# A change to a kernel

A Trainium2 kernel in Tile for eight cores. Each change is traced through the code before it is run; then its result is given, and at the end why.

## The inputs

From the reference program:

~~~python
D_MODEL = 1024
BATCH = 1
SEQ = 1024
DEPTH = 1
HEAD_DIM = 64
MIX_WIDTH = D_MODEL
ATTN_WIDTH = MIX_WIDTH // 2
FOURIER_WIDTH = MIX_WIDTH - ATTN_WIDTH
N_FOURIER_GROUPS = FOURIER_WIDTH // HEAD_DIM
N_Q_HEADS = ATTN_WIDTH // HEAD_DIM
Q_PER_KV = 4
N_KV_HEADS = N_Q_HEADS // Q_PER_KV
KV_WIDTH = N_KV_HEADS * HEAD_DIM
IN_PROJ_WIDTH = FOURIER_WIDTH + ATTN_WIDTH + 2 * KV_WIDTH
WINDOW = 128
BLOCK = 128
N_BUCKETS = 32
MAX_DISTANCE = 128
N_EXPERTS = 16
CAPACITY_FACTOR = 2
D_EXPERT = 1024
N_ADA = 6
EPS = 1e-6
kernel_name = "hybrid_fourier_window_gqa_ec_moe_block"
_drawn_inputs = setup_float32
def setup_float32(seed: int = 0) -> dict:
    key = jax.random.key(0)
    ks = jax.random.split(key, 18)
    f32 = jnp.float32
    nrm = lambda k, shape, s: jax.random.normal(k, shape, f32) * s
    L, D = DEPTH, D_MODEL
    return {
        "x": nrm(ks[0], (BATCH, SEQ, D), 1.0),
        "c": nrm(ks[1], (BATCH, D), 1.0),
        "rel_bias": nrm(ks[2], (N_BUCKETS, N_Q_HEADS), 0.5),
        "w_ada": nrm(ks[3], (L, D, N_ADA * D), 0.5 * D ** -0.5),
        "b_ada": nrm(ks[4], (L, N_ADA * D), 0.02),
        "norm_mix_g": 1.0 + nrm(ks[5], (L, D), 0.02),
        "norm_ffn_g": 1.0 + nrm(ks[6], (L, D), 0.02),
        "w_in": nrm(ks[7], (L, D, IN_PROJ_WIDTH), D ** -0.5),
        "w_fourier": nrm(ks[8], (L, N_FOURIER_GROUPS, HEAD_DIM, HEAD_DIM), HEAD_DIM ** -0.5),
        "b_fourier": nrm(ks[9], (L, N_FOURIER_GROUPS, HEAD_DIM), 0.02),
        "q_norm_g": 1.0 + nrm(ks[10], (L, HEAD_DIM), 0.02),
        "k_norm_g": 1.0 + nrm(ks[11], (L, HEAD_DIM), 0.02),
        "sink": nrm(ks[12], (L, N_Q_HEADS), 1.0),
        "w_out": nrm(ks[13], (L, MIX_WIDTH, D), MIX_WIDTH ** -0.5),
        "w_router": nrm(ks[14], (L, D, N_EXPERTS), D ** -0.5),
        "w_gate": nrm(ks[15], (L, N_EXPERTS, D, D_EXPERT), D ** -0.5),
        "w_up": nrm(ks[16], (L, N_EXPERTS, D, D_EXPERT), D ** -0.5),
        "w_down": nrm(ks[17], (L, N_EXPERTS, D_EXPERT, D), D_EXPERT ** -0.5),
    }
def setup_float32(seed=0):
    import zlib
    import numpy as np
    out = dict(_drawn_inputs(seed))
    spreads = {}
    factors = {'rel_bias': 4.848,
     'b_ada': 3.583,
     'norm_mix_g': 8.0,
     'norm_ffn_g': 8.0,
     'b_fourier': 8.0,
     'q_norm_g': 8.0,
     'k_norm_g': 8.0,
     'sink': 8.0}
    for name, (base, spread) in spreads.items():
        noise = np.random.default_rng([zlib.crc32(name.encode()), seed]).standard_normal(out[name].shape)
        drawn = base * np.exp(spread * noise) if base else spread * noise
        out[name] = __import__('jax').numpy.asarray(drawn.astype(out[name].dtype))
    for name, factor in factors.items():
        out[name] = (out[name] * factor).astype(out[name].dtype)
    return out
def setup_inputs():
    return {k: jnp.asarray(v).astype(jnp.bfloat16) for k, v in setup_float32(0).items()}
~~~

## The kernel

This version passes the check below. Parts that the changes do not touch are left out, as marked.

~~~python
import numpy as np
from concourse import bass, mybir
from concourse.libnrt import PhysicalAddress, get_dma_mask_from_physical, logical_to_physical_core_id
A = mybir.AluOpType
AF = mybir.ActivationFunctionType
AX = mybir.AxisListType
BF = mybir.dt.bfloat16
F16 = mybir.dt.float16
F32 = mybir.dt.float32
ALL8 = ("core_a", "core_b", "hbm")
NEG = -1e30
EPS = 1e-6
SYNC = mybir.DependencyInfo(mybir.DependencyClass.Sync, mybir.DependencyReason.DATA)
I32 = mybir.dt.int32
U32 = mybir.dt.uint32
LANES = 8
GROUP = [list(range(8))]
def input_shard_spec():
    return {
        "w_gate": (None, ALL8, None, None),
        "w_up": (None, ALL8, None, None),
        "w_down": (None, ALL8, None, None),
    }
# ... lines 24 to 34 left out
    dc = np.zeros((128, 256), np.float16)
    for h in range(2):
        s = slice(64 * h, 64 * h + 64)
        dc[s, s] = np.cos(a6) / 8
# ... lines 39 to 52 left out
def kernel(tc, ins, outs):
# ... lines 54 to 60 left out
    scr = nc.dram_tensor("bias_rows", [8, 512], BF)
    xn_d = [nc.dram_tensor(f"xn_rows{h}", [1024, 512], F16) for h in range(2)]
    parts = [nc.dram_tensor(f"part_rows{c}", [1024, 256], BF) for c in range(4)]
    V, S, G, T, Y = nc.vector, nc.scalar, nc.gpsimd, nc.tensor, nc.sync
    def after(later, earlier):
        tc.add_manual_dep(later.ins, earlier.ins.name, SYNC, reason="keep the DMA engines free for an exchange")
        return later
    order = tc.manual_schedule(engines={mybir.EngineType.PE, mybir.EngineType.SP, mybir.EngineType.DVE, mybir.EngineType.Activation, mybir.EngineType.Pool})
    with tc.sbuf_pool(name="keep", bufs=1) as keep, tc.psum_pool(name="ps", bufs=4) as pp, \
            tc.psum_pool(name="pt", bufs=2) as ptt, tc.psum_pool(name="ph", bufs=2) as phh, order:
        def bank(dt=F32):
            return pp.tile([128, 512 if dt == F32 else 1024], dt, name="ps")
        def tbank(dt=F32):
            return ptt.tile([128, 512 if dt == F32 else 1024], dt, name="pt")
        def hbank(dt=F32):
            return phh.tile([128, 512 if dt == F32 else 1024], dt, name="ph")
        wg = [keep.tile([128, 8, 1024], BF, name=f"wg{e}") for e in range(2)]
        wu = [keep.tile([128, 8, 1024], BF, name="wu0"), None]
        xn_v = [t[:, :].rearrange("(r p) c -> p r c", p=128) for t in xn_d]
        x1 = keep.tile([128, 1024], F32, name="x1")
        g2b = keep.tile([128, 1024], F32, name="g2b")
        aff_r = keep.tile([128, 8, 3], F32, name="aff_r")
        modA_all = keep.tile([128, 8, 2], F32, name="modA_all")
        modB_all = keep.tile([128, 8, 4], F32, name="modB_all")
        u_all = keep.tile([128, 8, 512], F16, name="u_all")
        G2 = keep.tile([128, 8], F32, name="G2")
        mod16 = keep.tile([128, 32], F16, name="mod16")
        id16 = keep.tile([128, 128], F16, name="id16")
        idbf = keep.tile([128, 128], BF, name="idbf")
        id32 = keep.tile([128, 128], F32, name="id32")
        flip = keep.tile([128, 128], BF, name="flip")
        iota = keep.tile([128, 128], F16, name="iota")
        pidx = keep.tile([128, 1], F32, name="pidx")
        eps = keep.tile([128, 1], F32, name="eps")
        ones16 = keep.tile([128, 8], F16, name="ones16")
        half16 = keep.tile([128, 1], F16, name="half16")
        meta = keep.tile([128, 8, 2, 3], F16, name="meta")
        code = keep.tile([128, 8, 2], I32, name="code")
        modA = modA_all[:].rearrange("p r j -> p (r j)")
        modB = modB_all[:].rearrange("p r j -> p (r j)")
        def diag_like(t, pattern_step, base, op, cm):
            V.memset(t[:], 1.0)
            G.affine_select(out=t[:], in_=t[:], compare_op=op, fill=0.0, base=base,
                            pattern=[[pattern_step, 128]], channel_multiplier=cm)
        one_cm = tc.sbuf_pool(name="one", bufs=1)
        rot_cm = tc.sbuf_pool(name="rot", bufs=3)
        with tc.collective(replica_groups=GROUP, shared_outs=[modA_all[:], modB_all[:], u_all[:], aff_r[:]] + [t[:, :] for t in xn_d], sems=6) as cc, \
                one_cm as one, rot_cm as rot:
            w_in = ins["w_in"][0].rearrange("(k p) e -> p k e", p=128)
            win = one.tile([128, 8, 1280], BF, name="win")
            Y.dma_start(out=win[:, 0:2, 512:1024], in_=w_in[:, 0:2, 512:1024])
            c8 = one.tile([128, 8], BF, name="c8")
            S.dma_start(out=c8[:], in_=ins["c"][0].rearrange("(p k) -> p k", p=128))
            gmix = one.tile([32, 128], BF, name="gmix")
# ... lines 115 to 118 left out
            wadaA = one.tile([128, 8, 256], BF, name="wadaA")
            Y.dma_start(out=wadaA[:], in_=w_ada[:, :, bass.ds(pid * 256, 256)])
            badaA = one.tile([1, 256], BF, name="badaA")
            Y.dma_start(out=badaA[:], in_=ins["b_ada"][:, bass.ds(pid * 256, 256)])
            xt = one.tile([128, 3, 1024], BF, name="xt")
# ... lines 124 to 126 left out
            rb = one.tile([33, 8], BF, name="rb")
            V.memset(rb[32:33], NEG)
            S.dma_start(out=rb[0:32], in_=ins["rel_bias"][:, :])
            oh = one.tile([33, 512], F16, name="oh")
            S.dma_start(out=oh[:], in_=oh_d[:, :])
            small = one.tile([32, 128], BF, name="small")
            V.memset(small[:], 0.0)
            brow = one.tile([8, 512], BF, name="brow")
            diag_like(id16, -1, 0, A.is_equal, 1)
            diag_like(idbf, -1, 0, A.is_equal, 1)
            diag_like(flip, 1, -127, A.is_equal, 1)
            diag_like(id32, -1, 0, A.is_equal, 1)
            G.iota(iota[:], pattern=[[1, 128]], base=0, channel_multiplier=0, allow_small_or_imprecise_dtypes=True)
            G.iota(pidx[:], pattern=[[0, 1]], base=0, channel_multiplier=1, allow_small_or_imprecise_dtypes=True)
            V.memset(ones16[:], 1.0)
            V.memset(half16[:], 0.5)
            G.iota(code[:], pattern=[[-256, 8], [0, 2]], base=2046, channel_multiplier=-2)
            V.memset(eps[:], EPS)
            G.iota(meta[:, :, :, 0], pattern=[[128, 8], [0, 2]], base=0, channel_multiplier=1, allow_small_or_imprecise_dtypes=True)
            G.dma_start(out=small[8:16], in_=ins["norm_ffn_g"][0].rearrange("(k p) -> k p", p=128))
            G.dma_start(out=small[16:20], in_=ins["b_fourier"][0].rearrange("(k g) d -> k (g d)", g=2))
            for row, name in ((20, "q_norm_g"), (21, "k_norm_g")):
                G.dma_start(out=small[row:row + 1].rearrange("o (h c) -> o h c", h=2), in_=ins[name][:, :].unsqueeze(1).to_broadcast([1, 2, 64]))
            wf = one.tile([128, 4, 128], BF, name="wf")
            V.memset(wf[:], 0.0)
            def keep_warm(where, n=512):
                T.matmul(where[:, 0:n], lhsT=idbf[:], rhs=idbf[:].unsqueeze(1).to_broadcast([128, 4, 128])[:, 0:n // 128], start=True, stop=True)
            def rsqrt(dst, src, scale):
                S.activation(out=dst, in_=src, func=AF.Ln, scale=scale, bias=eps[:])
                S.activation(out=dst, in_=dst, func=AF.Exp, scale=-0.5)
            wps0 = tbank()
            for _ in range(6):
                keep_warm(wps0)
            ce = one.tile([128, 8], F32, name="ce")
            V.tensor_scalar(out=ce[:], in0=c8[:], scalar1=-1.0, scalar2=80.0, op0=A.mult, op1=A.min)
            S.activation(out=ce[:], in_=ce[:], func=AF.Exp)
            V.tensor_scalar_add(ce[:], ce[:], 1.0)
            V.reciprocal(ce[:], ce[:])
            ca = one.tile([128, 8], F16, name="ca")
            V.tensor_tensor(out=ca[:], in0=ce[:], in1=c8[:], op=A.mult)
            bps = tbank()
            T.matmul(bps[0:8, :], lhsT=rb[:], rhs=oh[:], start=True, stop=True)
            S.copy(brow[:], bps[0:8, :])
            Y.dma_start(out=scr[:, :], in_=brow[:])
            def modulate(w, b, n, me):
                mps = hbank()
                for k in range(8):
                    for j in range(n):
                        T.matmul(mps[:, j:j + 1], lhsT=w[:, k, j * 128:j * 128 + 128], rhs=ca[:, k:k + 1],
                                 start=(k == 0 and j == 0), stop=False, skip_group_check=True)
                for j in range(n):
                    T.matmul(mps[:, j:j + 1], lhsT=b[:, j * 128:j * 128 + 128], rhs=ones16[0:1, 0:1], start=False, stop=True, skip_group_check=True)
                return V.tensor_copy(me[:], mps[:, 0:n])
            modA_me = one.tile([128, 2], F32, name="modA_me")
            gate1 = modulate(wadaA, badaA, 2, modA_me)
            inc = cc.remote_dma_broadcast_einops(modA_all[:], modA_me[:], remote_sem=cc.sems[0], repeat="R p j -> S p R j")
            cc.wait_inc(cc.sems[0], inc, acquire=[modA_all[:]])
            for _ in range(3):
                keep_warm(wps0)
            xss = one.tile([128, 3], F32, name="xss")
            xrs = one.tile([128, 3], F32, name="xrs")
            dg = one.tile([128, 3, 128], F16, name="dg")
            hT = one.tile([128, 8, 384], F16, name="hT")
            G1 = one.tile([128, 8], F32, name="G1")
            def norm(t):
                junk = rot.tile([128, 1024], BF, name="junk")
                if t < 2:
                    S.activation(out=junk[:], in_=xt[:, t], func=AF.Square, accum_out=xss[:, t:t + 1])
                else:
                    V.scalar_tensor_tensor(out=junk[:], in0=xt[:, t], scalar=1.0, in1=xt[:, t], op0=A.mult, op1=A.mult, accum_out=xss[:, t:t + 1])
            def factor(t):
                rsqrt(xrs[:, t:t + 1], xss[:, t:t + 1], 1.0 / 1024)
            def diag(t):
                V.tensor_scalar(out=dg[:, t], in0=id16[:], scalar1=xrs[:, t:t + 1], scalar2=None, op0=A.mult)
            def turn_x(t):
                tb = [bank(), bank()]
                for d in range(8):
                    T.matmul(tb[d % 2][:, d // 2 * 128:d // 2 * 128 + 128], lhsT=xt[:, t, d * 128:(d + 1) * 128], rhs=dg[:, t], start=True, stop=True)
                return tb
            def shape(t, tb):
                for d in range(8):
                    src, dst = tb[d % 2][:, d // 2 * 128:d // 2 * 128 + 128], hT[:, d, t * 128:(t + 1) * 128]
                    if d % 2:
                        S.activation(out=dst, in_=src, func=AF.Identity, scale=G1[:, d:d + 1], bias=modA[:, d:d + 1])
                    else:
                        V.tensor_scalar(out=dst, in0=src, scalar1=G1[:, d:d + 1], scalar2=modA[:, d:d + 1], op0=A.mult, op1=A.add)
# ... lines 213 to 222 left out
            vecg = one.tile([128, 8], F32, name="vecg")
# ... lines 224 to 234 left out
            bias = one.tile([128, 8, 386], BF, name="bias")
            Y.dma_start(out=bias[:, :, 0:384], in_=bass.AP(scr[:, :].tensor, 0, [[1, 128], [512, 8], [1, 384]]))
            sink = one.tile([128, 8], BF, name="sink")
            Y.dma_start(out=sink[:], in_=ins["sink"][0].partition_broadcast(128))
            edge = one.tile([128, 2], F32, name="edge")
            Y.dma_start(out=edge[:], in_=edge_d[bass.ds(pid, 1), :].to_broadcast([128, 2]))
            cs = one.tile([128, 8, 256], F16, name="cs")
            Y.dma_start(out=cs[:].rearrange("p k c -> p (k c)"), in_=cs_d[bass.ds(pid, 1), :, :].rearrange("o p c -> (o p) c"))
            dc = one.tile([128, 256], F16, name="dc")
# ... lines 244 to 248 left out
            vec = one.tile([128, 32], F32, name="vec")
            qk_g = one.tile([128, 1], F32, name="qk_g")
            v_sb = one.tile([128, 3, 128], F16, name="v_sb")
            kT = one.tile([128, 386], F16, name="kT")
            kss = one.tile([128, 14], F32, name="kss")
            kn = one.tile([128, 3, 128], F16, name="kn")
            sqk = one.tile([128, 3, 128], F32, name="sqk")
            sqq = one.tile([128, 512], F32, name="sqq")
            u_me = one.tile([128, 512], F16, name="u_me")
            qpair = one.tile([128, 4, 2, 64], F16, name="qpair")
            qT = one.tile([128, 4, 128], F16, name="qT")
# ... lines 260 to 279 left out
            S.square(sqk[:, 2:3], ksrc[1][:, 0:1, 0:128])
            V.tensor_reduce(out=kss[:, 0:6], in_=sqk[:].rearrange("p t (h c) -> p (t h) c", c=64), op=A.add, axis=AX.X)
            rsqrt(kss[:, 0:6], kss[:, 0:6], 1.0 / 64)
            qtp = tbank(F16)
            for i in range(4):
                T.transpose(qtp[:, i * 128:(i + 1) * 128], qpair[:, i].rearrange("p k c -> p (k c)"), id16[:])
            V.tensor_scalar(out=qT[:], in0=qtp[:, 0:512].rearrange("p (i q) -> p i q", i=4), scalar1=qk_g[:], scalar2=None, op0=A.mult)
            for b, n in ((0, 2), (1, 1)):
                V.tensor_tensor(out=kn[:, 2 * b:2 * b + n].rearrange("p t (h c) -> p t h c", h=2), in0=ksrc[b][:, 0:n, 0:128].rearrange("p t (h c) -> p t h c", h=2),
                                in1=kss[:, 4 * b:4 * b + 2 * n].rearrange("p (t h) -> p t h", t=n).unsqueeze(3).to_broadcast([128, n, 2, 64]), op=A.mult)
            V.tensor_scalar(out=bias[:, :, 0:128], in0=bias[:, :, 0:128], scalar1=edge[:, 0:1], scalar2=None, op0=A.add)
            V.tensor_scalar(out=bias[:, :, 256:384], in0=bias[:, :, 256:384], scalar1=edge[:, 1:2], scalar2=None, op0=A.add)
            V.tensor_copy(bias[:, :, 384:386], sink[:].unsqueeze(2).to_broadcast([128, 8, 2]))
            V.memset(kT[:, 384:386], 0.0)
            ups = hbank()
            ktp = tbank(F16)
            for d in range(8):
                if d == 7:
                    for t in range(3):
                        T.transpose(ktp[:, t * 128:(t + 1) * 128], kn[:, t], id16[:])
                T.matmul(ups[:], lhsT=hT[:, d, 128:256], rhs=win[:, d, 0:512], start=(d == 0), stop=(d == 7))
            S.copy(kT[:, 0:384], ktp[:, 0:384])
            gate2 = S.copy(u_me[:], ups[:])
            for b, n in ((0, 2), (1, 1)):
                S.copy(v_sb[:, 2 * b:2 * b + n], ksrc[b][:, 0:n, 128:256])
            inc = cc.remote_dma_broadcast_einops(u_all[:], u_me[:], remote_sem=cc.sems[1], repeat="R p c -> S p R c")
            cc.wait_inc(cc.sems[1], inc, acquire=[u_all[:]])
            wr = one.tile([128, 8, 16], BF, name="wr")
            after(Y.dma_start(out=wr[:], in_=ins["w_router"][0].rearrange("(k p) e -> p k e", p=128)), gate2)
            badaB = one.tile([1, 512], BF, name="badaB")
            Y.dma_start(out=badaB[:], in_=ins["b_ada"][:, bass.ds(pid * 512 + 2048, 512)])
            wadaB = one.tile([128, 8, 512], BF, name="wadaB")
            Y.dma_start(out=wadaB[:], in_=w_ada[:, :, bass.ds(pid * 512 + 2048, 512)])
            wout = one.tile([128, 8, 1024], BF, name="wout")
            w_out = ins["w_out"][0].rearrange("(k p) e -> p k e", p=128)
            for q in range(2):
                Y.dma_start(out=wout[:, 2 * q:2 * q + 2], in_=w_out[:, 2 * q:2 * q + 2])
            ab = one.tile([128, 4, 256], F16, name="ab")
            for ct in range(0, 4, 2):
                fps = tbank()
                for c in range(2):
                    T.matmul(fps[:, c * 256:c * 256 + 128], lhsT=dc[:, 0:128], rhs=wf[:, ct + c], start=True, stop=True)
                    T.matmul(fps[:, c * 256 + 128:c * 256 + 256], lhsT=dc[:, 128:256], rhs=wf[:, ct + c], start=True, stop=True)
                S.copy(ab[:, ct:ct + 2].rearrange("p a b -> p (a b)"), fps[:])
            nm = one.tile([128, 8], F32, name="nm")
            den = one.tile([128, 8], F32, name="den")
            yps = hbank()
            prs, lpss = {}, {}
            yT = one.tile([128, 8, 128], F16, name="yT")
            cu = one.tile([128, 4, 256], F16, name="cu")
            def spread(h):
                lpss[h] = bank()
                T.matmul(lpss[h][:, 0:386], lhsT=flip[:], rhs=bias[:, h], start=True, stop=False)
            def logits(h):
                kv, i = h // 4, h % 4
                lo = slice(64 * kv, 64 * kv + 64)
                lps = lpss.pop(h)
                T.matmul(lps[:, 0:386], lhsT=qT[lo, i], rhs=kT[lo, :], start=False, stop=True)
                V.tensor_reduce(out=nm[:, h:h + 1], in_=lps[:, 0:385], op=A.max, axis=AX.X, negate=True)
                prs[h] = rot.tile([128, 386], F16, name="pr", bufs=5)
                S.activation(out=prs[h][:, 0:385], in_=lps[:, 0:385], func=AF.Exp, bias=nm[:, h:h + 1], accum_out=den[:, h:h + 1])
            def weigh(h):
                kv = h // 4
                lo = slice(64 * kv, 64 * kv + 64)
                ptp = tbank(F16)
                for t in range(3):
                    T.transpose(ptp[:, t * 128:(t + 1) * 128], prs[h][:, t * 128:(t + 1) * 128], id16[:])
                pT = rot.tile([128, 384], F16, name="pT", bufs=4)
                if h % 2:
                    S.copy(pT[:], ptp[:, 0:384])
                else:
                    V.tensor_copy(pT[:], ptp[:, 0:384])
                return pT, lo
            def mix(h, pT, lo):
                for t in range(3):
                    T.matmul(yps[:, h * 64:(h + 1) * 64], lhsT=pT[:, t * 128:(t + 1) * 128], rhs=v_sb[:, t, lo], start=(t == 0), stop=(t == 2))
            dbanks = {}
            def fourier(ct):
                if ct % 2 == 0:
                    dbanks[ct // 2] = hbank()
                dps = dbanks[ct // 2][:, (ct % 2) * 256:(ct % 2) * 256 + 256]
                for r in range(8):
                    T.matmul(dps, lhsT=u_all[:, r, ct * 128:(ct + 1) * 128], rhs=cs[:, r], start=(r == 0), stop=(r == 7))
                if ct % 2:
                    S.copy(cu[:, ct - 1:ct + 1], dbanks[ct // 2][:].rearrange("p (a b) -> p a b", a=2))
            g1b = one.tile([128, 1024], F32, name="g1b")
            rbase = one.tile([128, 16], F32, name="rbase")
            wrs = one.tile([128, 8, 16], F16, name="wrs")
            def across(dst, base, half, where, copy):
                for i in range(4):
                    col = base + half * 4 + i
                    T.matmul(where[:, i * 128:(i + 1) * 128], lhsT=mod16[:, col:col + 1].to_broadcast([128, 128]), rhs=id16[:], start=True, stop=True)
                copy(dst[:, half * 512:(half + 1) * 512], where[:])
            held = {}
            modB_me = one.tile([128, 4], F32, name="modB_me")
            for h in range(2):
                spread(h)
            for h in range(13):
                if h < 8:
                    logits(h)
                if h + 2 < 8:
                    spread(h + 2)
                if 0 <= h - 3 < 8:
                    held[h - 3] = weigh(h - 3)
                if 0 <= h - 5 < 8:
                    mix(h - 5, *held[h - 5])
                if h in (5, 6, 7, 8):
                    fourier(h - 5)
            gateB = modulate(wadaB, badaB, 4, modB_me)
            inc = cc.remote_dma_broadcast_einops(modB_all[:], modB_me[:], remote_sem=cc.sems[5], repeat="R p j -> S p R j")
            cc.wait_inc(cc.sems[5], inc, acquire=[modB_all[:]])
            for q in range(2, 4):
                after(Y.dma_start(out=wout[:, 2 * q:2 * q + 2], in_=w_out[:, 2 * q:2 * q + 2]), gateB)
            gsrc = ins["w_gate"][0, 0].rearrange("(k p) f -> p k f", p=128)
            for q in range(4):
                Y.dma_start(out=wg[0][:, 2 * q:2 * q + 2], in_=gsrc[:, 2 * q:2 * q + 2])
            usrc = ins["w_up"][0, 0].rearrange("(k p) f -> p k f", p=128)
            for q in range(2):
                Y.dma_start(out=wu[0][:, 2 * q:2 * q + 2], in_=usrc[:, 2 * q:2 * q + 2])
            V.reciprocal(den[:], den[:])
            ya = one.tile([128, 512], F16, name="ya")
            V.tensor_tensor(out=ya[:].rearrange("p (h c) -> p h c", h=8), in0=yps[:].rearrange("p (h c) -> p h c", h=8),
                            in1=den[:].unsqueeze(2).to_broadcast([128, 8, 64]), op=A.mult)
            fps = tbank()
            for ct in range(4):
                yfp = fps[:, ct * 128:(ct + 1) * 128]
                T.matmul(yfp, lhsT=ab[:, ct, 0:128], rhs=cu[:, ct, 0:128], start=True, stop=False)
                T.matmul(yfp, lhsT=ab[:, ct, 128:256], rhs=cu[:, ct, 128:256], start=False, stop=True)
            ytp = tbank(F16)
            for i in range(4):
                T.transpose(ytp[:, i * 128:(i + 1) * 128], ya[:, i * 128:(i + 1) * 128], id16[:])
            S.copy(yT[:, 4:8], ytp[:, 0:512].rearrange("p (i q) -> p i q", i=4))
            V.tensor_tensor(out=yT[:, 0:4], in0=fps[:].rearrange("p (a b) -> p a b", a=4), in1=vec[:, 16:20].unsqueeze(2).to_broadcast([128, 4, 128]), op=A.add)
            xss2 = one.tile([128, 4], F32, name="xss2")
            x1h = one.tile([128, 1024], F16, name="x1h")
            xtp = tbank(F16)
            xn2T = one.tile([128, 1024], F16, name="xn2T")
            rps = hbank()
            def send(c):
                inc = cc.remote_dma_broadcast_einops(xn_v[c], x1h[:, c * 512:(c + 1) * 512], remote_sem=cc.sems[3 + c], repeat="R p c -> S p R c")
                cc.wait_inc(cc.sems[3 + c], inc, acquire=[xn_v[c]])
            def turn(c):
                for d in (2 * c, 2 * c + 1):
                    T.transpose(xtp[:, d * 128:(d + 1) * 128], x1h[:, d * 128:(d + 1) * 128], id16[:])
                if c % 2:
                    sl = slice((c - 1) * 256, (c + 1) * 256)
                    V.tensor_copy(xn2T[:, sl], xtp[:, sl])
            opss = [bank() for _ in range(4)]
            for c in range(4):
                for ct in range(4):
                    T.matmul(opss[c][:, 0:256], lhsT=yT[:, ct], rhs=wout[:, ct, c * 256:c * 256 + 256], start=(ct == 0), stop=False)
            V.scalar_tensor_tensor(out=G2[:], in0=modB[:, 16:24], scalar=1.0, in1=vec[:, 8:16], op0=A.add, op1=A.mult)
            V.tensor_copy(mod16[:], modB)
            V.tensor_tensor(out=wrs[:], in0=wr[:], in1=G2[:].unsqueeze(2).to_broadcast([128, 8, 16]), op=A.mult)
            for half in range(2):
                across(g1b, 0, half, hbank(), S.copy)
            bps2 = tbank()
            for d in range(8):
                T.matmul(bps2[:, 0:16], lhsT=mod16[:, 8 + d:9 + d].to_broadcast([128, 128]), rhs=wr[:, d], start=(d == 0), stop=(d == 7))
            V.tensor_copy(rbase[:], bps2[:, 0:16])
            for c in range(4):
                sl = slice(c * 256, c * 256 + 256)
                ops = opss[c]
                for ct in (4, 5, 6, 7):
                    T.matmul(ops[:, 0:256], lhsT=yT[:, ct], rhs=wout[:, ct, sl], start=False, stop=(ct == 7))
                V.tensor_tensor(out=x1[:, sl], in0=ops[:, 0:256], in1=g1b[:, sl], op=A.mult)
                V.tensor_tensor(out=x1[:, sl], in0=x1[:, sl], in1=xt[:, 1, sl], op=A.add)
                S.activation(out=x1h[:, sl], in_=x1[:, sl], func=AF.Copy, scale=xrs[:, 1:2])
                junk = rot.tile([128, 1024], BF, name="junk")
                S.activation(out=junk[:, 0:256], in_=x1h[:, sl], func=AF.Square, accum_out=xss2[:, c:c + 1])
                if c == 1:
                    send(0)
                if c:
                    turn(c - 1)
            turn(3)
            for d in range(8):
                T.matmul(rps[:, 0:16], lhsT=xn2T[:, d * 128:(d + 1) * 128], rhs=wrs[:, d], start=(d == 0), stop=(d == 7))
            g2ps = [bank(), bank()]
            ss2 = one.tile([128, 1], F32, name="ss2")
            eps2 = one.tile([128, 1], F32, name="eps2")
            V.scalar_tensor_tensor(out=eps2[:], in0=xrs[:, 1:2], scalar=EPS, in1=xrs[:, 1:2], op0=A.mult, op1=A.mult)
            V.tensor_reduce(out=ss2[:], in_=xss2[:], op=A.add, axis=AX.X)
            S.activation(out=ss2[:], in_=ss2[:], func=AF.Ln, scale=1.0 / 1024, bias=eps2[:])
            S.activation(out=ss2[:], in_=ss2[:], func=AF.Exp, scale=-0.5)
            rmx = one.tile([128, 1], F32, name="rmx")
            rsum = one.tile([128, 1], F32, name="rsum")
            lg = one.tile([128, 16], F32, name="lg")
            aff = one.tile([128, 16], F32, name="aff")
            pay = one.tile([128, 8, 3], F32, name="pay")
            V.tensor_copy(pay[:, :, 2], ss2[:].to_broadcast([128, 8]))
            V.scalar_tensor_tensor(out=lg[:], in0=rps[:, 0:16], scalar=ss2[:], in1=rbase[:], op0=A.mult, op1=A.add)
            V.tensor_reduce(out=rmx[:], in_=lg[:], op=A.max, axis=AX.X)
            V.tensor_scalar(out=rmx[:], in0=rmx[:], scalar1=-1.0, scalar2=None, op0=A.mult)
            S.activation(out=aff[:], in_=lg[:], func=AF.Exp, bias=rmx[:], accum_out=rsum[:])
            for half in range(2):
                across(g2b, 24, half, g2ps[half], S.copy)
            wps1 = tbank()
            for _ in range(6):
                keep_warm(wps1)
            V.reciprocal(rsum[:], rsum[:])
            V.tensor_scalar(out=pay[:, :, 0:2], in0=aff[:].rearrange("p (s e) -> p s e", s=8), scalar1=rsum[:], scalar2=2.0 ** -27, op0=A.mult, op1=A.max)
            inc = cc.remote_dma_broadcast_einops(aff_r[:], pay[:], remote_sem=cc.sems[2], rearrange="R p S e -> S p R e")
            cc.wait_inc(cc.sems[2], inc, acquire=[aff_r[:]])
            send(1)
        with tc.sbuf_pool(name="two", bufs=1, reuse_waits="tile") as two, tc.sbuf_pool(name="rot2", bufs=3, reuse_waits="tile") as rot2:
            masks = [two.tile([128, 1024], F16, name=f"mask{i}") for i in range(8)]
            key = two.tile([128, 8, 2], F32, name="key")
            key1 = two.tile([128, 8, 2], F32, name="key1")
# ... lines 488 to 492 left out
            arow = [two.tile([128, 1024], F32, name=f"arow{e}") for e in range(2)]
            aps = []
            for e in range(2):
                for half in range(2):
                    aps.append(bank())
                    for i in range(4):
                        R = half * 4 + i
                        T.transpose(aps[-1][:, i * 128:(i + 1) * 128], key1[:, R, e:e + 1].to_broadcast([128, 128]), id32[:])
            def fill(e):
                V.tensor_copy(arow[e][:, 0:512], aps[2 * e][:])
                S.copy(arow[e][:, 512:1024], aps[2 * e + 1][:])
            wd = [two.tile([128, 8, 1024], BF, name=f"wd{e}") for e in range(2)]
            wu[1] = two.tile([128, 8, 1024], BF, name="wu1")
            def load(w, name, e, qs, gate):
                src = ins[name][0, e].rearrange("(k p) f -> p k f", p=128)
                for q in qs:
                    after(Y.dma_start(out=w[e][:, 2 * q:2 * q + 2], in_=src[:, 2 * q:2 * q + 2]), gate)
            zero = two.tile([128, 2048], BF, name="zero")
            G.memset(zero[:], 0.0)
            def clear(cs):
                for c in cs:
                    Y.dma_start(out=parts[c][:, :].rearrange("(p k) c -> p (k c)", p=128), in_=zero[:])
            load(wu, "w_up", 0, (2, 3), gate3)
            load(wd, "w_down", 0, (0, 1), gate3)
            widths = (256, 256, 256, 256)
            cols = [slice(sum(widths[:c]), sum(widths[:c + 1])) for c in range(4)]
            split = (["V", "S", "V", "S", "V", "V", "S", "V"], ["S", "V", "S", "V", "S", "V", "S", "V"])
            rank = two.tile([128, 2, 8], F32, name="rank")
            pick = two.tile([128, 2, 8, 128], F16, name="pick")
            xT = two.tile([128, 2, 8, 128], F16, name="xT")
            wsl = two.tile([128, 2], F32, name="wsl")
            rkps = [hbank(), hbank()]
            gates = {}
            def compare(e):
                for R in range(8):
                    w, m = split[e][R], masks[R]
                    if w == "S":
                        S.activation(out=m[:], in_=arow[e][:], func=AF.Sign, scale=-1.0, bias=key[:, R, e:e + 1])
                    else:
                        gates[e, R] = V.tensor_scalar(out=m[:], in0=arow[e][:], scalar1=key[:, R, e:e + 1], scalar2=None, op0=A.is_lt)
            def count(e, warm=None):
                for n, R in enumerate((range(8), (0, 2, 1, 4, 3, 6, 5, 7))[e]):
                    weight = half16[:] if split[e][R] == "S" else ones16[:, 0:1]
                    for J in range(8):
                        T.matmul(rkps[e][:, J:J + 1], lhsT=masks[R][:, J * 128:(J + 1) * 128], rhs=weight,
                                 start=(n == 0 and J == 0), stop=(n == 7), skip_group_check=True)
                    for _ in range(((1, 1, 1, 1, 0, 0, 0, 0), (1, 1, 1, 0, 1, 0, 0, 0))[e][n]):
                        keep_warm(warm)
            idx = two.tile([128, 2], I32, name="idx")
            dgs = two.tile([128, 2, 128], F16, name="dgs")
            xg = [[two.tile([128, 512], F16, name=f"xg{e}_{h}") for h in range(2)] for e in range(2)]
            def choose(e):
                V.tensor_scalar(out=rank[:, e], in0=rkps[e][:, 0:8], scalar1=64.0 * split[e].count("S"), scalar2=None, op0=A.add)
                mp = tbank()
                warm = tbank()
                for J in range(8):
                    V.tensor_scalar(out=pick[:, e, J], in0=iota[:], scalar1=rank[:, e, J:J + 1], scalar2=None, op0=A.is_equal)
                    T.matmul(mp[:, 0:3], lhsT=pick[:, e, J], rhs=meta[:, J, e], start=(J == 0), stop=(J == 7))
                    if e == 0 and J < 7:
                        keep_warm(warm, 128)
                gates[e] = V.tensor_copy(idx[:, e:e + 1], mp[:, 0:1])
                V.tensor_scalar(out=dgs[:, e], in0=id16[:], scalar1=mp[:, 1:2], scalar2=None, op0=A.mult)
                V.tensor_scalar(out=wsl[:, e:e + 1], in0=mp[:, 2:3], scalar1=2.0 ** -15, scalar2=None, op0=A.mult)
            def rows(e):
                return bass.IndirectOffsetOnAxis(ap=idx[:, e:e + 1].bitcast(U32), axis=0)
            def gather(e):
                for h in range(2):
                    G.indirect_dma_start(xg[e][h][:], None, xn_d[h][:, :], rows(e))
            def settle(e):
                gb = [bank(), bank()]
                for d in range(8):
                    T.matmul(gb[d % 2][:, d // 2 * 128:d // 2 * 128 + 128], lhsT=xg[e][d // 4][:, d % 4 * 128:(d % 4 + 1) * 128], rhs=dgs[:, e], start=True, stop=True)
                for d in range(8):
                    src = gb[d % 2][:, d // 2 * 128:d // 2 * 128 + 128]
                    if d % 2:
                        S.activation(out=xT[:, e, d], in_=src, func=AF.Identity, scale=G2[:, d:d + 1], bias=modB[:, 8 + d:9 + d])
                    else:
                        V.tensor_scalar(out=xT[:, e, d], in0=src, scalar1=G2[:, d:d + 1], scalar2=modB[:, 8 + d:9 + d], op0=A.mult, op1=A.add)
            act = [two.tile([128, 8, 128], BF, name=f"act{e}") for e in range(2)]
            def project(w, e, half):
                ps = bank()
                for d in range(8):
                    for i in range(4):
                        f = half * 4 + i
                        T.matmul(ps[:, i * 128:(i + 1) * 128], lhsT=w[e][:, d, f * 128:(f + 1) * 128], rhs=xT[:, e, d],
                                 start=(d == 0 and i == 0), stop=(d == 7), skip_group_check=True)
                return ps
            def gate(e, half):
                gp = project(wg, e, half)
                sg = rot2.tile([128, 512], F32, name="sg")
                gates["silu"] = S.activation(out=sg[:], in_=gp[:], func=AF.Silu)
                return sg
            def up(e, half, sg):
                ps = project(wu, e, half)
                V.tensor_tensor(out=act[e][:, half * 4:half * 4 + 4].rearrange("p a b -> p (a b)"), in0=sg[:], in1=ps[:], op=A.mult)
# ... lines 588 to 613 left out
            recv_t = keep.tile([128, 8192], BF, name="wg0")
            out_all = [keep.tile([128, 8, 256], BF, name=f"out_all{c}") for c in range(n_c)]
# ... lines 616 to 618 left out
            with tc.collective(replica_groups=GROUP, shared_outs=recvs + [t[:] for t in out_all], sems=2 * n_c + 2) as cc:
                y0 = two.tile([128, 4, 256], BF, name="y0")
# ... lines 621 to 638 left out
                y1 = two.tile([128, 4, 256], BF, name="y1")
                def down(cs):
                    yps = {c: hbank() for c in cs}
                    for c, fs in (((0, range(4)), (1, range(2)), (0, range(4, 8)), (1, range(2, 8))) if len(cs) == 2 else ((cs[0], range(8)),)):
                        for f in fs:
                            T.matmul(yps[c][:, 0:256], lhsT=act[1][:, f], rhs=wd[1][:, f, cols[c]], start=(f == 0), stop=(f == 7))
                    for c in cs:
                        V.scalar_tensor_tensor(out=y1[:, c], in0=yps[c][:, 0:256], scalar=wsl[:, 1:2], in1=g2b[:, cols[c]], op0=A.mult, op1=A.mult)
                        G.indirect_dma_start(parts[c][:, :], rows(1), y1[:, c], None, compute_op=A.add)
                def exchange(c):
                    inc = cc.remote_dma_broadcast_einops(recvs[c], parts[c][:, :].rearrange("(s p) c -> p s c", p=128), remote_sem=cc.sems[c],
                                                          local_sem=cc.sems[2 * n_c + 1], rearrange="R p S c -> S p R c")
                    cc.wait_inc(cc.sems[c], inc, acquire=[recvs[c]])
                def sent(c):
                    cc.wait_inc(cc.sems[2 * n_c + 1], nc.gpsimd.remote_dma_broadcast_local_sem_inc, acquire_for_writing=[parts[c][:, :]], block_collective=(c == n_c - 1))
                def total(c):
                    sl, w = cols[c], widths[c]
                    fps = hbank()
                    for R in range(8):
                        T.matmul(fps[:, 0:w], lhsT=idbf[:], rhs=recvs[c][:, R], start=(R == 0), stop=(R == 7))
                    V.tensor_tensor(out=out_all[c][:, 0], in0=fps[:, 0:w], in1=x1[:, sl], op=A.add)
                def deliver(c):
                    sl = cols[c]
                    for arm in tc.SwitchCoreId([mybir.EngineType.Pool], n=256):
                        r = arm.logical % 8
                        if r == 0:
                            cc.wait_inc(cc.sems[n_c + c], 7 * LANES, acquire=[out_all[c][:]])
                        else:
                            home = logical_to_physical_core_id(arm.logical - r, arm.node_id_4, trn_type="TRN2")
# ... lines 668 to 671 left out
                            cc.remote_dma(out_all[c][:, r], out_all[c][:, 0], remote_sem=cc.sems[n_c + c], pid=to.pnc, routing_id=to.rid,
                                          dma_engine_mask=sum(1 << k for k in lanes), local_sem=cc.sems[2 * n_c])
                            cc.wait_inc(cc.sems[2 * n_c], LANES, acquire_for_writing=[out_all[c][:, 0]], block_collective=(c == n_c - 1))
                    with tc.If(pid == 0):
                        Y.dma_start(out=out[0].rearrange("(r p) c -> p r c", p=128)[:, :, sl], in_=out_all[c][:])
# ... lines 677 to 696 left out
~~~

## The check

Each version is built for the chip and then run in the instruction-level simulator with its race detector on. The run must end, and the outputs must be finite and agree with the reference within bounds. A version can fail by a data race, a semaphore race, a deadlock, NaN or inf, wrong values, a read of memory that it has not written, or a refusal by the build. The simulator fills memory that was never written with NaN and refuses most reads of bytes that still belong to an earlier tile. Tile gives a tile its slot at its first write; tiles of one tag take their slots in the order in which the code first writes them, while other ready work may be reordered; a deadlock over slots is found when the kernel is built.

## Change 1, to the kernel above

~~~diff
--- before.py
+++ after.py
@@ -144,7 +144,10 @@
             V.memset(eps[:], EPS)
             G.iota(meta[:, :, :, 0], pattern=[[128, 8], [0, 2]], base=0, channel_multiplier=1, allow_small_or_imprecise_dtypes=True)
             G.dma_start(out=small[8:16], in_=ins["norm_ffn_g"][0].rearrange("(k p) -> k p", p=128))
-            G.dma_start(out=small[16:20], in_=ins["b_fourier"][0].rearrange("(k g) d -> k (g d)", g=2))
+            bfr = one.tile([1, 512], BF, name="bfr")
+            G.dma_start(out=bfr[:].rearrange("o (g d) -> o g d", g=8), in_=ins["b_fourier"][:, :, :])
+            onesr = one.tile([1, 128], F16, name="onesr")
+            V.memset(onesr[:], 1.0)
             for row, name in ((20, "q_norm_g"), (21, "k_norm_g")):
                 G.dma_start(out=small[row:row + 1].rearrange("o (h c) -> o h c", h=2), in_=ins[name][:, :].unsqueeze(1).to_broadcast([1, 2, 64]))
             wf = one.tile([128, 4, 128], BF, name="wf")
@@ -291,12 +294,18 @@
             V.tensor_scalar(out=bias[:, :, 256:384], in0=bias[:, :, 256:384], scalar1=edge[:, 1:2], scalar2=None, op0=A.add)
             V.tensor_copy(bias[:, :, 384:386], sink[:].unsqueeze(2).to_broadcast([128, 8, 2]))
             V.memset(kT[:, 384:386], 0.0)
+            lpss = {}
+            def spread(h):
+                lpss[h] = bank()
+                T.matmul(lpss[h][:, 0:386], lhsT=flip[:], rhs=bias[:, h], start=True, stop=False)
             ups = hbank()
             ktp = tbank(F16)
             for d in range(8):
                 if d == 7:
                     for t in range(3):
                         T.transpose(ktp[:, t * 128:(t + 1) * 128], kn[:, t], id16[:])
+                    for h in range(2):
+                        spread(h)
                 T.matmul(ups[:], lhsT=hT[:, d, 128:256], rhs=win[:, d, 0:512], start=(d == 0), stop=(d == 7))
             S.copy(kT[:, 0:384], ktp[:, 0:384])
             gate2 = S.copy(u_me[:], ups[:])
@@ -312,24 +321,14 @@
             Y.dma_start(out=wadaB[:], in_=w_ada[:, :, bass.ds(pid * 512 + 2048, 512)])
             wout = one.tile([128, 8, 1024], BF, name="wout")
             w_out = ins["w_out"][0].rearrange("(k p) e -> p k e", p=128)
-            for q in range(2):
+            for q in range(4):
                 Y.dma_start(out=wout[:, 2 * q:2 * q + 2], in_=w_out[:, 2 * q:2 * q + 2])
-            ab = one.tile([128, 4, 256], F16, name="ab")
-            for ct in range(0, 4, 2):
-                fps = tbank()
-                for c in range(2):
-                    T.matmul(fps[:, c * 256:c * 256 + 128], lhsT=dc[:, 0:128], rhs=wf[:, ct + c], start=True, stop=True)
-                    T.matmul(fps[:, c * 256 + 128:c * 256 + 256], lhsT=dc[:, 128:256], rhs=wf[:, ct + c], start=True, stop=True)
-                S.copy(ab[:, ct:ct + 2].rearrange("p a b -> p (a b)"), fps[:])
             nm = one.tile([128, 8], F32, name="nm")
             den = one.tile([128, 8], F32, name="den")
             yps = hbank()
-            prs, lpss = {}, {}
+            prs = {}
             yT = one.tile([128, 8, 128], F16, name="yT")
             cu = one.tile([128, 4, 256], F16, name="cu")
-            def spread(h):
-                lpss[h] = bank()
-                T.matmul(lpss[h][:, 0:386], lhsT=flip[:], rhs=bias[:, h], start=True, stop=False)
             def logits(h):
                 kv, i = h // 4, h % 4
                 lo = slice(64 * kv, 64 * kv + 64)
@@ -370,13 +369,28 @@
                     col = base + half * 4 + i
                     T.matmul(where[:, i * 128:(i + 1) * 128], lhsT=mod16[:, col:col + 1].to_broadcast([128, 128]), rhs=id16[:], start=True, stop=True)
                 copy(dst[:, half * 512:(half + 1) * 512], where[:])
+            ab = one.tile([128, 4, 256], F16, name="ab")
+            def fold():
+                for ct in range(0, 4, 2):
+                    fps = tbank()
+                    for c in range(2):
+                        T.matmul(fps[:, c * 256:c * 256 + 128], lhsT=dc[:, 0:128], rhs=wf[:, ct + c], start=True, stop=True)
+                        T.matmul(fps[:, c * 256 + 128:c * 256 + 256], lhsT=dc[:, 128:256], rhs=wf[:, ct + c], start=True, stop=True)
+                    S.copy(ab[:, ct:ct + 2].rearrange("p a b -> p (a b)"), fps[:])
             held = {}
             modB_me = one.tile([128, 4], F32, name="modB_me")
-            for h in range(2):
-                spread(h)
             for h in range(13):
                 if h < 8:
                     logits(h)
+                if h == 2:
+                    fold()
+                if h == 8:
+                    gateB = modulate(wadaB, badaB, 4, modB_me)
+                    inc = cc.remote_dma_broadcast_einops(modB_all[:], modB_me[:], remote_sem=cc.sems[5], repeat="R p j -> S p R j")
+                    cc.wait_inc(cc.sems[5], inc, acquire=[modB_all[:]])
+                    gsrc = ins["w_gate"][0, 0].rearrange("(k p) f -> p k f", p=128)
+                    for q in range(4):
+                        after(Y.dma_start(out=wg[0][:, 2 * q:2 * q + 2], in_=gsrc[:, 2 * q:2 * q + 2]), gateB)
                 if h + 2 < 8:
                     spread(h + 2)
                 if 0 <= h - 3 < 8:
@@ -385,17 +399,6 @@
                     mix(h - 5, *held[h - 5])
                 if h in (5, 6, 7, 8):
                     fourier(h - 5)
-            gateB = modulate(wadaB, badaB, 4, modB_me)
-            inc = cc.remote_dma_broadcast_einops(modB_all[:], modB_me[:], remote_sem=cc.sems[5], repeat="R p j -> S p R j")
-            cc.wait_inc(cc.sems[5], inc, acquire=[modB_all[:]])
-            for q in range(2, 4):
-                after(Y.dma_start(out=wout[:, 2 * q:2 * q + 2], in_=w_out[:, 2 * q:2 * q + 2]), gateB)
-            gsrc = ins["w_gate"][0, 0].rearrange("(k p) f -> p k f", p=128)
-            for q in range(4):
-                Y.dma_start(out=wg[0][:, 2 * q:2 * q + 2], in_=gsrc[:, 2 * q:2 * q + 2])
-            usrc = ins["w_up"][0, 0].rearrange("(k p) f -> p k f", p=128)
-            for q in range(2):
-                Y.dma_start(out=wu[0][:, 2 * q:2 * q + 2], in_=usrc[:, 2 * q:2 * q + 2])
             V.reciprocal(den[:], den[:])
             ya = one.tile([128, 512], F16, name="ya")
             V.tensor_tensor(out=ya[:].rearrange("p (h c) -> p h c", h=8), in0=yps[:].rearrange("p (h c) -> p h c", h=8),
@@ -403,14 +406,13 @@
             fps = tbank()
             for ct in range(4):
                 yfp = fps[:, ct * 128:(ct + 1) * 128]
-                T.matmul(yfp, lhsT=ab[:, ct, 0:128], rhs=cu[:, ct, 0:128], start=True, stop=False)
+                T.matmul(yfp, lhsT=bfr[:, ct * 128:(ct + 1) * 128], rhs=onesr[:], start=True, stop=False)
+                T.matmul(yfp, lhsT=ab[:, ct, 0:128], rhs=cu[:, ct, 0:128], start=False, stop=False)
                 T.matmul(yfp, lhsT=ab[:, ct, 128:256], rhs=cu[:, ct, 128:256], start=False, stop=True)
-            ytp = tbank(F16)
-            for i in range(4):
-                T.transpose(ytp[:, i * 128:(i + 1) * 128], ya[:, i * 128:(i + 1) * 128], id16[:])
-            S.copy(yT[:, 4:8], ytp[:, 0:512].rearrange("p (i q) -> p i q", i=4))
-            V.tensor_tensor(out=yT[:, 0:4], in0=fps[:].rearrange("p (a b) -> p a b", a=4), in1=vec[:, 16:20].unsqueeze(2).to_broadcast([128, 4, 128]), op=A.add)
+            S.copy(yT[:, 0:4], fps[:].rearrange("p (a b) -> p a b", a=4))
             xss2 = one.tile([128, 4], F32, name="xss2")
+            xrs2 = one.tile([128, 1], F32, name="xrs2")
+            V.tensor_tensor(out=xrs2[:], in0=xrs[:, 1:2], in1=xrs[:, 1:2], op=A.mult)
             x1h = one.tile([128, 1024], F16, name="x1h")
             xtp = tbank(F16)
             xn2T = one.tile([128, 1024], F16, name="xn2T")
@@ -425,9 +427,17 @@
                     sl = slice((c - 1) * 256, (c + 1) * 256)
                     V.tensor_copy(xn2T[:, sl], xtp[:, sl])
             opss = [bank() for _ in range(4)]
+            def project_out(cts, c):
+                for ct in cts:
+                    T.matmul(opss[c][:, 0:256], lhsT=yT[:, ct], rhs=wout[:, ct, c * 256:c * 256 + 256], start=(ct == 0), stop=(ct == 7))
             for c in range(4):
-                for ct in range(4):
-                    T.matmul(opss[c][:, 0:256], lhsT=yT[:, ct], rhs=wout[:, ct, c * 256:c * 256 + 256], start=(ct == 0), stop=False)
+                project_out((0, 1), c)
+            ytp = tbank(F16)
+            for i in range(4):
+                T.transpose(ytp[:, i * 128:(i + 1) * 128], ya[:, i * 128:(i + 1) * 128], id16[:])
+            S.copy(yT[:, 4:8], ytp[:, 0:512].rearrange("p (i q) -> p i q", i=4))
+            for c in range(4):
+                project_out((2, 3), c)
             V.scalar_tensor_tensor(out=G2[:], in0=modB[:, 16:24], scalar=1.0, in1=vec[:, 8:16], op0=A.add, op1=A.mult)
             V.tensor_copy(mod16[:], modB)
             V.tensor_tensor(out=wrs[:], in0=wr[:], in1=G2[:].unsqueeze(2).to_broadcast([128, 8, 16]), op=A.mult)
@@ -440,13 +450,18 @@
             for c in range(4):
                 sl = slice(c * 256, c * 256 + 256)
                 ops = opss[c]
-                for ct in (4, 5, 6, 7):
-                    T.matmul(ops[:, 0:256], lhsT=yT[:, ct], rhs=wout[:, ct, sl], start=False, stop=(ct == 7))
+                project_out((4, 5, 6, 7), c)
                 V.tensor_tensor(out=x1[:, sl], in0=ops[:, 0:256], in1=g1b[:, sl], op=A.mult)
                 V.tensor_tensor(out=x1[:, sl], in0=x1[:, sl], in1=xt[:, 1, sl], op=A.add)
-                S.activation(out=x1h[:, sl], in_=x1[:, sl], func=AF.Copy, scale=xrs[:, 1:2])
+                gate4 = S.activation(out=x1h[:, sl], in_=x1[:, sl], func=AF.Copy, scale=xrs[:, 1:2])
                 junk = rot.tile([128, 1024], BF, name="junk")
-                S.activation(out=junk[:, 0:256], in_=x1h[:, sl], func=AF.Square, accum_out=xss2[:, c:c + 1])
+                if c < 3:
+                    S.activation(out=junk[:, 0:256], in_=x1h[:, sl], func=AF.Square, accum_out=xss2[:, c:c + 1])
+                else:
+                    V.scalar_tensor_tensor(out=junk[:, 0:256], in0=x1[:, sl], scalar=xrs2[:], in1=x1[:, sl], op0=A.mult, op1=A.mult, accum_out=xss2[:, c:c + 1])
+                if c == 1:
+                    usrc = ins["w_up"][0, 0].rearrange("(k p) f -> p k f", p=128)
+                    after(Y.dma_start(out=wu[0][:, 0:2], in_=usrc[:, 0:2]), gate4)
                 if c == 1:
                     send(0)
                 if c:
@@ -457,7 +472,7 @@
             g2ps = [bank(), bank()]
             ss2 = one.tile([128, 1], F32, name="ss2")
             eps2 = one.tile([128, 1], F32, name="eps2")
-            V.scalar_tensor_tensor(out=eps2[:], in0=xrs[:, 1:2], scalar=EPS, in1=xrs[:, 1:2], op0=A.mult, op1=A.mult)
+            V.tensor_scalar(out=eps2[:], in0=xrs2[:], scalar1=EPS, scalar2=None, op0=A.mult)
             V.tensor_reduce(out=ss2[:], in_=xss2[:], op=A.add, axis=AX.X)
             S.activation(out=ss2[:], in_=ss2[:], func=AF.Ln, scale=1.0 / 1024, bias=eps2[:])
             S.activation(out=ss2[:], in_=ss2[:], func=AF.Exp, scale=-0.5)
@@ -468,8 +483,7 @@
             pay = one.tile([128, 8, 3], F32, name="pay")
             V.tensor_copy(pay[:, :, 2], ss2[:].to_broadcast([128, 8]))
             V.scalar_tensor_tensor(out=lg[:], in0=rps[:, 0:16], scalar=ss2[:], in1=rbase[:], op0=A.mult, op1=A.add)
-            V.tensor_reduce(out=rmx[:], in_=lg[:], op=A.max, axis=AX.X)
-            V.tensor_scalar(out=rmx[:], in0=rmx[:], scalar1=-1.0, scalar2=None, op0=A.mult)
+            V.tensor_reduce(out=rmx[:], in_=lg[:], op=A.max, axis=AX.X, negate=True)
             S.activation(out=aff[:], in_=lg[:], func=AF.Exp, bias=rmx[:], accum_out=rsum[:])
             for half in range(2):
                 across(g2b, 24, half, g2ps[half], S.copy)
@@ -512,7 +526,7 @@
             def clear(cs):
                 for c in cs:
                     Y.dma_start(out=parts[c][:, :].rearrange("(p k) c -> p (k c)", p=128), in_=zero[:])
-            load(wu, "w_up", 0, (2, 3), gate3)
+            load(wu, "w_up", 0, (1, 2, 3), gate3)
             load(wd, "w_down", 0, (0, 1), gate3)
             widths = (256, 256, 256, 256)
             cols = [slice(sum(widths[:c]), sum(widths[:c + 1])) for c in range(4)]
~~~

### Trace

1. Hunks in order.
   - a: `small[16:20]` loses its load. New `bfr` [1,512] BF (Pool DMA) and `onesr` [1,128] F16 (Vector memset).
   - b: `lpss` and `spread` move up. `spread(0)` and `spread(1)` run at `d == 7` of the `ups` loop, tag `ps`.
   - c: all four `wout` quarters load early. The `ab` block leaves this place.
   - d: `fold()` (tag `pt`) runs at `h == 2`. `modulate(wadaB, ...)` (tag `ph`), the `cc.sems[5]` exchange and the `wg[0]` loads move into the loop at `h == 8`.
   - e: the old gateB block goes, along with two `wu[0]` loads.
   - f: the Fourier bias becomes a one-row matmul into `fps`. `xrs2` is new. The `ytp` transposes move down.
   - g: `project_out` splits the out projection over `opss` (tag `ps`).
   - h: the square of `c == 3` moves to Vector. One `wu[0]` load is gated by `gate4`.
   - i: `eps2` comes from `xrs2`. `rmx` uses `negate=True`. The later `wu` load covers q = 1, 2, 3.

2. Hunk a. `bfr` viewed as "o g d" is [1, 8, 64], and `ins["b_fourier"][:, :, :]` is [1, 8, 64] because 512/64 = 8. Flat index g*64+d is ct*128 + (g%2)*64 + d, which is the layout the old row `k` of `small` carried. `V.memset(small[:], 0.0)` still covers rows 16 to 19, so a transpose of `small` reads written zeros. Both new tiles are written before the matmul that reads them, and `one` has bufs=1 with fresh names. The growth is 1,280 bytes per partition.

3. Hunk b. Does `spread` read `bias` before its edits? The `V.tensor_scalar` edits on columns 0:128 and 256:384 and the copy into 384:386 stand above the loop, so the dependency is recorded. Each spread opens its own `ps` tile with `start=True, stop=False`, and `logits(h)` closes it with `start=False, stop=True`. The matmul into `ups` at d = 7 writes a different tile, hence another bank, so no zero region is shared.
   Slots: `ksrc` is read by `v_sb` copies that follow `gate2`, which waits for the last `ups` matmul behind the spreads. If `ksrc` holds two `ps` tiles, two of the four remain for the spreads. The allocation lies in left-out lines 260 to 279, so this point stays undecided.

4. Hunk c. `wout` is a fresh tile written once per quarter: q = 0 to 3 gives k = 0:2, 2:4, 4:6, 6:8. All eight k are covered. The removed `after` was a timing edge, and the data dependency from load to matmul remains.

5. Hunk d, `fold()`. At h = 2, `logits(2)` has run and no `weigh` has, since `weigh(0)` comes at h = 3. The `pt` tag has two slots. The two `fps` tiles each end at an `S.copy` into `ab`, which depends on no later matmul, and `ktp` is released by `S.copy(kT...)`. The Scalar copies follow the `Exp` of earlier heads, whose logits are already issued. No cycle arises here.

6. Hunk d, `modulate` at h = 8. It calls `mps = hbank()`, and `hbank` draws from `tc.psum_pool(name="ph", bufs=2)`. Which `ph` tiles are live then? Trips by hand:
   - Before the loop: `ups` is written, then read by `gate2 = S.copy(u_me[:], ups[:])`, after which its slot is free.
   - h = 0 to 4: no `ph` write.
   - h = 5: `mix(0)` is the first write of `yps`, slot one. `fourier(0)` then sets `dbanks[0] = hbank()` and writes it, slot two.
   - h = 6: `mix(1)` writes `yps`. `fourier(1)` fills the other half, and `ct % 2` is 1, so `S.copy(cu[:, 0:2], ...)` lets `dbanks[0]` go.
   - h = 7: `mix(2)`, then `fourier(2)` takes `dbanks[1]` in the freed slot and fills columns 0:256.
   - h = 8: the order inside the trip is `logits` (skipped), `modulate`, `weigh(5)`, `mix(3)`, `fourier(3)`.

   At `modulate`, `yps` is live: `mix(3)` to `mix(7)` still write it, and `V.tensor_tensor(out=ya[:]..., in0=yps[:]...)` reads it after the loop. `dbanks[1]` is live too: `fourier(3)` still writes columns 256:512, and only then does `S.copy(cu[:, 2:4], ...)` read it. Two slots, two live tiles, and `mps` is a third.

7. Can the first matmul into `mps` wait for one of them? The nearest release is the `S.copy` from `dbanks[1]`. It needs the eight matmuls of `fourier(3)`, which stand after `modulate` on `nc.tensor`. The release of `yps` needs `mix(7)` at h = 12, also later on `nc.tensor`.
   Could ready PE work pass the blocked matmul? The kernel opens `order = tc.manual_schedule(engines={mybir.EngineType.PE, ...})` and enters it in the `with` that covers this loop. PE and the four other engines are all named, so their instructions are taken in written order. The Trainium skill's TensorE page says that PE pulls only LDWEIGHTS ahead while MATMULs stay in program order, so the chip's own reordering does not help either.
   The cycle is: first `mps` matmul waits for a `ph` slot; the slot waits for the copy of `dbanks[1]`; that copy waits for `fourier(3)`; `fourier(3)` stands behind `mps` on PE.

8. Was this cycle present before? The old `gateB = modulate(...)` came after the loop ended at h = 12. By then `fourier(3)` and its copy were written, so one of the two slots came free while `yps` stayed. The move to h = 8 creates the third live tile; at h = 9 the copy would already have preceded it.

9. Hunk f. `lhsT=bfr[:, ct*128:...]` is [1,128] and `rhs=onesr[:]` is [1,128]: K = 1, output [128,128] equal to the bias along columns, as `vec[:, 16:20]` broadcast. The three matmuls of each `ct` run start, middle, stop, and one group closes before the next `start` clears the bank's bits, so finished columns keep their data, as the skill's PSUM page describes for `first_mm`. `xrs2` is written from `xrs[:, 1:2]`, filled long before.

10. Hunk g. For each c, ct = 0, 1 then 2, 3 then 4 to 7 run with `start` only at 0 and `stop` only at 7, in four separate `ps` tiles. By then every `lpss` tile has been read by its `Exp`. `yT[:, 4:8]` is copied before ct = 4, and `ytp` in `pt` follows `fps`, read by `S.copy(yT[:, 0:4], ...)`.

11. Hunks h and i. The Vector form gives x1² · xrs² summed into `xss2[:, 3:4]`, the same quantity as squaring `x1h` apart from F16 rounding. All its tensors are in SBUF. `eps2` = EPS · xrs² is unchanged algebraically. `wu[0]` gets k = 0:2 at c == 1 and 2:8 by the later `load`. `cc.sems[5]` keeps a single increment and a single wait. Readers of `modB` come after the new wait.

12. Weighing. The slot cycle at h = 8 rests on printed lines: `bufs=2`, `yps` and `dbanks[1]` both unfinished, and `mps` first written ahead of `fourier(3)` in a manually scheduled PE order. It arises on every core and does not depend on timing, so the build should meet it before any value is computed. The `ps` question of step 3 is only possible and would end the same way. The remaining doubt is whether the manual schedule lets ready PE work pass a blocked tile. The forecast is a deadlock over the `ph` slots, found at build.

Verdict before the run: it deadlocks (chance of passing: 7 in 100).

### Result

The version deadlocked.

~~~text
concourse.bass_interp.DeadlockException: Deadlock detected!
Tile ph_566 (needed by I-567, InstMatmult from kernel.py::178) is waiting for a slot of tag 'ph' (without tag= or offset=, a tile's tag is its name) of pool 'ph' (bufs=2); all of that tag's slots are held by ph_436, ph_557.
If the tiles on a line above must be live at the same time, raise bufs= for their tag or give some of them another tag.
Core 0, ins I-568, InstMatmult from kernel.py::178 deadlocked waiting for instruction I-567, InstMatmult from kernel.py::178 to start in instruction I-568
Core 0, ins I-569, InstMatmult from kernel.py::178 deadlocked waiting for instruction I-567, InstMatmult from kernel.py::178 to start in instruction I-569
Core 0, ins I-571, InstMatmult from kernel.py::178 deadlocked waiting for instruction I-568, InstMatmult from kernels/tile_own_2
~~~

## Trying a fix

Steps 6 and 7 found this: `ph_566` is `mps`, needed by I-567, its first matmul; holders `ph_436` and `ph_557` are `yps` and `dbanks[1]`. I-568 and I-569 queue behind; the message is cut. Step 8 names the cure: `fourier(3)` must precede `modulate`, as at h = 9.

~~~diff
--- before.py
+++ after.py
@@ -385,5 +385,5 @@
                 if h == 2:
                     fold()
-                if h == 8:
+                if h == 9:
                     gateB = modulate(wadaB, badaB, 4, modB_me)
                     inc = cc.remote_dma_broadcast_einops(modB_all[:], modB_me[:], remote_sem=cc.sems[5], repeat="R p j -> S p R j")
~~~

At h = 9 the matmuls of `fourier(3)` and the copy of `cu[:, 2:4]` stand ahead of `modulate`, so the slot of `dbanks[1]` comes free while `yps` keeps the other. `mps` needs only that one. The matmul order shows the early spreads ahead of I-567, so their `ps` slots were likely granted. Later faults that the stop hid remain possible: the bias row, the split projection and the new load gates; none shows a cycle or an unwritten read. Chance of passing: 86 in 100.

The patched version passed the check.

The run confirms that one trip later is enough; the patched version was not run on a chip. The patch cures the fault for the check. It gives up the place ahead of `weigh(5)`, `mix(3)` and `fourier(3)`. `logits` is skipped at h = 9, so the block now stands directly behind `fourier(3)`. "`fourier(3)` must precede `modulate`" is too strong: the message also allows another tag. No run tested the other hunks alone.

## Why change 1 failed

The kernel's stated check supplies the rule: a tile takes its slot at its first write. A tile whose release needs matmuls that stand later on PE cannot give its slot to an earlier one, because `tc.manual_schedule` names `EngineType.PE` and the written order holds. Before the change `modulate(wadaB, ...)` stood after the loop, behind `fourier(3)` and its copy into `cu`, and that order protected it.

On a chip. The build stops while the instructions are being ordered, so no program exists and nothing reaches a chip.

The trace in hindsight. The forecast of the trace was right, and steps 6 and 7 decided it. Recounted, the trips agree: `mix(0)` at h = 5, `fourier(2)` at h = 7, `mix(3)` at h = 8, `mix(7)` at h = 12. The 1,280 bytes of step 2 also hold.

Step 11 is false in "`cc.sems[5]` keeps a single increment": one broadcast call stands there, but each of eight senders adds 2 to every receiver's semaphore. Nothing turned on it.

Step 3 rested on left-out lines about `ksrc`. The patched version keeps the early spreads and passed, so that `ps` doubt is closed. Step 12's "on every core" rests on the code, whose loop has no branch on the core; the printed part of the message shows only Core 0.

To carry over. When a block that draws a tile from a pool moves earlier under a manual schedule, list the tiles of that tag that are already first written and still await writes or reads at the new place, add the new tile, and compare their number with `bufs=`.
